# A change to a kernel

A Trainium2 kernel in raw Bass. Each change is traced through the code before it is run; then its result is given, and at the end why.

## The inputs

From the reference program:

~~~python
D_MODEL = 1024
BATCH = 1
SEQ = 256
DEPTH = 2
N_MIXERS = 2
N_POOL_GROUPS = 4
POOL_GROUP = D_MODEL // N_POOL_GROUPS
POOL_WINDOWS = (2, 4, 8, 16)
N_HEADS = 16
QK_NOPE = 64
QK_ROPE = 32
V_HEAD = 64
Q_LORA = D_MODEL // 4
KV_LORA = D_MODEL // 8
ROPE_THETA = 10000.0
D_FF = 11 * D_MODEL // 4
Q_BLOCK = 128
EPS = 1e-6
N_MOD = 9
N_POOL_LAYERS = (DEPTH + 1) // 2
N_MLA_LAYERS = DEPTH // 2
ATTN_SCALE = (QK_NOPE + QK_ROPE) ** -0.5
DEPTH_2 = 1
CONV_DIM = 512
CONV_WIDTH = 3
NSA_HEADS = 8
NSA_KV_GROUPS = 2
NSA_HPG = NSA_HEADS // NSA_KV_GROUPS
NSA_HEAD_DIM = 64
NSA_DIM = NSA_HEADS * NSA_HEAD_DIM
CMP_LEN = 32
CMP_STRIDE = 16
CMP_HIDDEN = 256
SLC_LEN = 64
SLC_TOPN = 8
SLC_FORCE_BONUS = 1e6
WINDOW = 512
NSA_QBLOCK = 64
GDN_HEADS = 4
GDN_HEAD_DIM = 128
GDN_DIM = GDN_HEADS * GDN_HEAD_DIM
GDN_CONV = 4
GDN_CHUNK = 64
N_BRANCH = 3
BRANCH_DIM = 512
D_IN = 3 * CONV_DIM + NSA_DIM + 6 * NSA_KV_GROUPS * NSA_HEAD_DIM + 3 * NSA_HEADS + 4 * GDN_DIM + 2 * GDN_HEADS
def setup_inputs(seed=0):
    out = dict(first_inputs(seed))
    for name, value in second_inputs(seed + 1).items():
        if name != "x":
            out[name + "_2"] = value
    return out
def setup_inputs(seed=0):
    import zlib
    import numpy as np
    out = dict(_drawn_inputs(seed))
    spreads = {}
    factors = {'pool_b': 3.349,
     'mla_q_norm': 4.126,
     'norm_mix_2': 5.455,
     'nsa_qk_gain_2': 57.127,
     'cmp_pe_2': 64.0,
     'gdn_a_log_2': 3.159,
     'gdn_out_gain_2': 64.0,
     'b_gate_2': 24.499,
     'norm_ffn_2': 19.041,
     'b_router_group_2': 26.766,
     'b_router_expert_2': 57.524,
     'cmp_w1_2': 3.42,
     'cmp_w2_2': 3.11}
    for name, (base, spread) in spreads.items():
        noise = np.random.default_rng([zlib.crc32(name.encode()), seed]).standard_normal(out[name].shape)
        drawn = base * np.exp(spread * noise) if base else spread * noise
        out[name] = __import__('jax').numpy.asarray(drawn.astype(out[name].dtype))
    for name, factor in factors.items():
        out[name] = (out[name] * factor).astype(out[name].dtype)
    return out
~~~

## The kernel

This version passes the check below. Parts that the changes do not touch are left out, as marked.

~~~python
from contextlib import ExitStack
import concourse.bass as bass
from concourse import mybir
F32 = mybir.dt.float32
F32R = mybir.dt.float32r
ALU = mybir.AluOpType
ACT = mybir.ActivationFunctionType
AX = mybir.AxisListType
P = 128
S = 256
D = 1024
KT = D // P
TT = S // P
SLOT = KT * P
CHUNK = 3 * SLOT
RING = 6
EARLY = 3
EPS = 1e-6
DEPTH = 2
NF = 2816 // P
# ... lines 21 to 29 left out
CAP = 64
ADA = [6, 18, 18, 6]
# ... lines 32 to 34 left out
BASE = {}
# ... lines 36 to 39 left out
    BASE[_n] = _at
    _at += _c
NCHUNK = _at
# ... lines 43 to 53 left out
def build(nc, stream, cols_d, ident_d, x_d, masks_d, out_d):
    ctx = ExitStack()
    with ctx:
        def sb(name, shape):
            return ctx.enter_context(nc.sbuf_tensor(name, shape, F32))
        names = {}
        def sem(name):
            if name not in names:
                names[name] = ctx.enter_context(nc.semaphore(name))
            return names[name]
        ring = sb("ring", [P, RING, CHUNK])
# ... lines 65 to 70 left out
        cst = sb("cst", [P, 3 * P + CAP + 32])
        most = ctx.enter_context(nc.sbuf_tensor("most", [1, 1], mybir.dt.int32))
        mod = sb("mod", [P, DEPTH, 72])
        modA = sb("modA", [P, DEPTH, 3, KT])
        modC = sb("modC", [P, DEPTH, 3, KT])
        silc = sb("silc", [P, KT])
# ... lines 77 to 81 left out
        psA = ctx.enter_context(nc.psum_tensor("psA", [P, 4, 512], F32))
        psG = ctx.enter_context(nc.psum_tensor("psG", [P, 2, 512], F32))
        psS = ctx.enter_context(nc.psum_tensor("psS", [P, 2, 512], F32))
        ident, ones, before = cst[:, 0:P], cst[:, P:2 * P], cst[:, 2 * P:3 * P]
        iota = cst[:, 3 * P:3 * P + CAP]
        fold = cst[:, 3 * P + CAP:3 * P + CAP + 32]
# ... lines 88 to 94 left out
        def chunk(n, a=0, b=CHUNK):
            return ring[:, n % RING, a:b]
        Y, SQ = tiles(0, 2), tiles(2, 2)
        ADW = blk(23, 2)[:, 0:12 * P].rearrange("p (m n) -> p m n", m=12)
        ADN = blk(25)[:, 0:6 * P].rearrange("p (m n) -> p m n", m=6)
        ADR = blk(23)
# ... lines 101 to 105 left out
        WG = [part(4 + 4 * b, 4).rearrange("p (h n) -> p h n", h=2) for b in range(2)]
# ... lines 107 to 111 left out
        chunk_used, h_ready, x_ready = sem("chunk_used"), sem("h_ready"), sem("x_ready")
        full = [sem(f"chunk_full{j}") for j in range(RING)]
        def arrived(eng, n, i=0):
            if isinstance(i, int):
                eng.wait_ge(full[(n + i) % RING], 16 * ((n + i) // RING + 1))
            else:
                eng.wait_ge(full[n % RING], i * 16 // RING + 16 * (n // RING + 1))
        def take_over(eng, stage):
            arrived(eng, BASE[stage] - 1 + RING)
# ... lines 121 to 123 left out
            def link(self, ins, name=None):
                name = name or self.name
                self.n[name] = self.n.get(name, 0) + 1
                ins.then_inc(sem(name), 1)
                self.eng.wait_ge(sem(name), self.n[name])
# ... lines 129 to 132 left out
        def pre_cols(n):
            if n < 6:
                i, s = divmod(n, 3)
                return (lambda k: modA[:, i, s, k:k + 1]), (lambda k: mod[:, i, 24 * s + k:24 * s + k + 1])
            name = "norm_mix" if n == 6 else "norm_ffn"
            return (lambda k: col(name, k)), None
        block = ctx.enter_context(nc.Block())
        @block.sync
# ... lines 141 to 152 stand in the diff
                    sp.dma_start(ring[:, j, :], stream[bass.ds(i + j, 1), :, :].rearrange("o p n -> (o p) n")).then_inc(full[j], 16)
            for n in range(whole, NCHUNK):
                sp.wait_ge(chunk_used, n + 1 - RING)
                sp.dma_start(ring[:, n % RING, :], stream[n, :, :]).then_inc(full[n % RING], 16)
            for b in range(4):
                sp.wait_ge(x_ready, 4 * 8 + b + 1)
                sp.dma_start(out_d[:, 2 * b:2 * b + 2, :], X[:, 2 * b:2 * b + 2, :]).then_inc(sem("out_written"), 16)
            sp.wait_ge(sem("out_written"), 64)
# ... lines 161 to 261 left out
        SP_ = {n: i + 1 for i, n in enumerate(["cmp1", "fold", "w2", "sums", "vturn", "qrow", "krow"])}
        SA = {n: i + 1 for i, n in enumerate(["hpart", "qsq", "hid", "ksq", "kcsq", "root"])}
        SD = {n: i + 1 for i, n in enumerate(["bl", "kvc", "rr", "vg", "uq", "ready"])}
# ... lines 265 to 278 left out
        def _(pe):
            def mm(out, lhsT, rhs, start, stop):
                return nc.tensor.matmul(out, lhsT, rhs, start=start, stop=stop, skip_group_check=True)
            pe.wait_ge(sem("cst_in"), 16)
            def ada(g0, wide, g=0):
                pe.wait_ge(sem("ada_step"), g * 16 + (16 * (g0 - 1) + (8 if wide else 16)))
                src, m0, n = (ADW, 0, 12) if wide else (ADN, 12, 6)
                for m in range(n):
                    at = psS[:, 1, m0 + m:m0 + m + 1] if isinstance(g, int) else \
# ... lines 288 to 311 stand in the diff
                              SQ[:, k, 64 * g:64 * g + 64], start=first, stop=final)
                return last
            def spread(n, post):
                pe.wait_ge(sem("norm_inv"), norm_at(n, post) + 1)
                for g in range(4):
                    last = mm(norm_rows(post)[:, 64 * g:64 * g + 64], ident[:, 32 * g:32 * g + 1].to_broadcast([P, P]),
                              RC, start=(g == 0), stop=True)
                last.then_inc(sem("norm_row"), 1)
# ... lines 320 to 325 left out
            def pre_norm(n):
                pre_sums(n)
                spread(n, False)
            def post_norm(n):
                for i, k in enumerate((0, 1, 2, 3, 4, 5, 6, 7) if n == 1 else (0, 1, 2, 3, 6, 7, 4, 5)):
# ... lines 331 to 336 left out
                spread(n, True)
            def ffn(t0, nf, layer, na=0, g0=0):
                def gate_up(i, f):
                    t = t0 + f
                    pe.wait_ge(sem("lo_gu"), i + (t + 1))
                    if t >= 2:
                        pe.wait_ge(sem("act_ready"), i + (t - 1))
                    for u in range(2):
                        out = psG[:, t % 2, u * S:(u + 1) * S]
                        w = WG[f % 2][:, :, u * SLOT:(u + 1) * SLOT]
# ... lines 347 to 353 left out
                def down(i, f, first=False, final=False):
                    t = t0 + f
                    pe.wait_ge(sem("lo_dn"), i + (t + 1))
                    pe.wait_ge(sem("act_ready"), i + (t + 1))
                    for m in range(KT):
                        for g, h in ((1, 0), (0, 1), (0, 0)):
                            last = mm(psA[:, m // 2, (m % 2) * S:(m % 2 + 1) * S],
                                      WD[f % 3][:, g, m * P:(m + 1) * P], AP[:, t % 2, h, :],
                                      start=(first and m % 2 == 0 and g == 1), stop=final and g == h == 0)
                    last.then_inc(sem("down_done"), 1)
                def first_gate_up():
                    w = WG[0]
# ... lines 366 to 372 stand in the diff
                    for k in range(KT):
                        pe.wait_ge(sem("h_hi"), 8 * layer + k + 1)
                        for u in range(2):
                            term(u, 0, 0, k)
# ... lines 377 to 391 stand in the diff
                if na:
                    with pe.Fori(0, na // RING) as g:
                        i = g * RING
                        for j in range(RING):
                            if j == 4:
# ... lines 397 to 400 left out
                if na < whole:
                    with pe.Fori(na, whole, RING) as i:
                        for j in range(RING):
# ... lines 404 to 409 left out
            def pool():
                c = BASE["pool"]
                arrived(pe, c)
                take_over(pe, "pool")
                for m in range(KT):
                    g, dt = divmod(m, 2)
                    pe.wait_ge(sem("pooled"), g + 1)
                    for k in range(2):
                        a = (g * 4 + dt * 2 + k) * P
                        last = mm(psA[:, m // 2, (m % 2) * S:(m % 2 + 1) * S], chunk(c, a, a + P),
                                  SQ[:, 2 * g + k, :], start=(m % 2 == 0 and k == 0),
                                  stop=(k == 1))
                last.then_inc(chunk_used, 1)
            def mla():
# ... lines 424 to 496 left out
                mm(psS[:, 0, 0:S], ones, LSQ[:, 0, :], start=True, stop=True).then_inc(sem("mla_sum"), 1)
# ... lines 498 to 503 left out
                pe.sem_inc(chunk_used, 1)
# ... lines 505 to 521 left out
                for u in range(HEADS):
                    j = (u + 3) // 2
                    if u % 2 == 1 and j < HEADS // 2:
                        pe.wait_ge(sem("mla_kvout"), 8)
                        pe.wait_ge(sem("mla_q"), j)
                        if j in (2, 6):
                            pe.sem_inc(chunk_used, 1)
# ... lines 529 to 536 left out
                pe.sem_inc(chunk_used, 1)
                for m in range(KT):
# ... lines 539 to 544 left out
                    if s == 2 or m == KT - 1:
                        last.then_inc(chunk_used, 1)
            def hybrid():
# ... lines 548 to 557 left out
                def fill(s):
                    what, r, m = kind(s)
                    bank, a, n = slot_bank(s)
# ... lines 561 to 594 left out
                    if chunk_ends(s):
                        pe.sem_inc(chunk_used, 1)
# ... lines 597 to 603 left out
                def spread(out, rows, n, t):
                    return mm(out, ident[0:n, t:t + 1].to_broadcast([n, P]), rows, start=True, stop=True)
# ... lines 606 to 771 left out
                pe.sem_inc(chunk_used, 3)
# ... lines 773 to 872 left out
                for m in range(KT):
# ... lines 874 to 879 left out
                    if s == 2:
                        last.then_inc(chunk_used, 1)
                last.then_inc(sem("hyb_acc"), 1)
            def router():
# ... lines 884 to 890 left out
                last.then_inc(chunk_used, 1)
# ... lines 892 to 899 left out
                mm(psS[:, 0, E:2 * E], ones, ASG[:, 0, :], start=False, stop=True).then_inc(sem("rt_cnt"), 1)
                pe.wait_ge(sem("rt_max1"), 1)
                nc.tensor.transpose(psS[0:1, 0, 256:256 + P], blk(22)[:, 128:129], ident).then_inc(sem("rt_max1t"), 1)
# ... lines 903 to 919 left out
            def half_used(r, p, g, ins):
                if p or not isinstance(r, int) or g < 48 - 6 * EARLY:
                    ins.then_inc(chunk_used, 1)
            def sparse():
# ... lines 924 to 975 left out
                def scatter(r, p, final=False):
                    pe.wait_ge(sem("sp_ys"), r * 12 + 2 * (p + 1))
                    first = isinstance(r, int) and p == 0
# ... lines 979 to 1005 left out
            def dense():
                t0 = 4 * NF
# ... lines 1008 to 1021 left out
                def step(r, p):
# ... lines 1023 to 1025 left out
                    for j in range(8):
                        e, f = divmod(j, FE)
                        pe.wait_ge(sem("act_ready"), r * 24 + (n + j - 1))
                        for u in range(2):
                            for k in range(KT):
                                last = mm(psG[:, j % 2, u * S:(u + 1) * S],
# ... lines 1032 to 1035 left out
                    pe.sem_inc(chunk_used, 5)
                    for h in range(2):
                        for f in range(FE):
                            for e in range(2):
# ... lines 1040 to 1042 left out
                                for m in range(4 * h, 4 * h + 4):
                                    first = isinstance(r, int) and p == 0 and e == f == 0 and m % 2 == 0
                                    last = mm(psA[:, m // 2, (m % 2) * S:(m % 2 + 1) * S],
                                              pair_half(r, p, g, (m % 4) * P, P), HD[:, e * FE + f, :],
                                              start=first, stop=(e == 1 and f == FE - 1))
                                if g % 6 == 5:
                                    half_used(r, p, g, last)
                step(0, 0)
                with pe.Fori(0, 5) as r:
                    for j in range(3):
                        step(r, 1 + j)
                pe.wait_ge(chunk_used, NCHUNK)
# ... lines 1055 to 1069 stand in the diff
            pool()
            post_norm(1)
            pre_norm(2)
            ffn(NF, NF, 1, ADA[2], 4)
            post_norm(2)
            pre_norm(3)
            ffn(2 * NF, NF, 2, ADA[3], 7)
# ... lines 1077 to 1081 left out
            ffn(3 * NF, NF, 3)
# ... lines 1083 to 1095 left out
        def _(ac):
# ... lines 1097 to 1100 left out
            def weight_parts(i, j, c, t, f):
                arrived(ac, c, j)
                if f >= 2:
                    ac.wait_ge(sem("down_done"), i + (t - 1))
                A(WG[f % 2][:, 0, :], chunk(c, 0, 2 * SLOT), ACT.Copy).then_inc(sem("hi_gu"), 1)
                A(WD[f % 3][:, 0, :], chunk(c, 2 * SLOT, CHUNK), ACT.Copy).then_inc(sem("hi_dn"), 1)
# ... lines 1107 to 1109 left out
            def high_gate_up(c):
                arrived(ac, c)
                A(WG[0][:, 0, :], chunk(c, 0, 2 * SLOT), ACT.Copy).then_inc(sem("hi_gu"), 1)
            def high_down(c):
                A(WD[0][:, 0, :], chunk(c, 2 * SLOT, CHUNK), ACT.Copy).then_inc(sem("hi_dn"), 1)
            def pre_norm(n, layer=None):
                for b in range(4):
                    ac.wait_ge(x_ready, 4 * n + b + 1)
                    A(SQ[:, 2 * b:2 * b + 2, :], X[:, 2 * b:2 * b + 2, :], ACT.Square).then_inc(sem("pre_sq"), 1)
# ... lines 1119 to 1135 stand in the diff
                if n != 1:
                    ac.wait_ge(*done)
                for b in range(4 if n == 1 else 3):
                    if n == 1:
                        ac.wait_ge(sem("y_ready"), b + 1)
                    y = Y[:, 2 * b:2 * b + 2, :].rearrange("p k s -> p (k s)") if n == 1 else psA[:, b, :]
# ... lines 1142 to 1145 left out
                if n != 1:
                    for k in range(2, 6):
                        last = A(Y[:, k, :], psA[:, k // 2, (k % 2) * S:(k % 2 + 1) * S], ACT.Copy,
# ... lines 1149 to 1151 left out
                if layer is not None:
                    high_gate_up(BASE[f"ffn{layer}"])
            def silu(i, t):
# ... lines 1155 to 1157 left out
                A(sg[:, t % 2, :], psG[:, t % 2, 0:S], ACT.Silu).then_inc(sem("silu_ready"), 1)
            def ffn(c0, t0, nf, na=0):
                def one(i, f):
                    silu(i, t0 + f)
                    ac.wait_ge(sem("hidden"), i + (t0 + f + 1))
                    A(AP[:, f % 2, 0, :], act[:, f % 2, :], ACT.Copy).then_inc(sem("hidden_hi"), 1)
# ... lines 1164 to 1178 left out
            def mla():
# ... lines 1180 to 1182 left out
                A(KR, psA[:, 1, 0:S], ACT.Copy).then_inc(sem("mla_sq"), 1)
# ... lines 1184 to 1194 left out
                for b in range(4):
                    ac.wait_ge(sem("mla_kv"), b + 1)
                    A(KH[0:64, 4 * b:4 * b + 4:2, :], psA[0:64, b, :].rearrange("p (a s) -> p a s", a=2),
                      ACT.Copy).then_inc(sem("mla_kvout"), 1)
# ... lines 1199 to 1217 left out
                for u in range(HEADS):
# ... lines 1219 to 1223 left out
                    A(PTB[:, u % 4, :], psG[:, u % 2, :], ACT.Copy).then_inc(sem("mla_pt"), 1)
                    if (u % 2 == 0 and u) or u == HEADS - 1:
                        p = (u + 1) // 2 - 1 if u == HEADS - 1 else u // 2 - 1
                        ac.wait_ge(sem("mla_pv"), p + 1)
                        A(MO[:, p, :], psS[:, 1, 0:S], ACT.Copy).then_inc(sem("mla_o"), 1)
            def hybrid():
# ... lines 1230 to 1235 left out
                def high(s):
                    c, a = slot_at(s)
                    arrived(ac, c)
                    A(WS[s % 3][:, 0, :], chunk(c, a, a + SLOT), ACT.Copy).then_inc(sem("slot_hi"), 1)
# ... lines 1240 to 1245 left out
                def tick(s):
# ... lines 1247 to 1252 left out
                    if s in (5, 11):
                        dst, src = UK[:, s // 3 - 1:s // 3 + 1, :], pair(s)
                        A(dst[0:64], src[0:64], ACT.Copy)
                        A(dst[64:P, :, 0:S - 1], src[64:P, :, 1:S], ACT.Copy).then_inc(sem("u_act"), 1)
                    elif s in (17, 19):
                        A(UZ[:, s - 17:s - 15, :], pair(s), ACT.Silu).then_inc(sem("u_act"), 1)
                    elif s in (33, 35):
                        A(UQ[:, s - 33:s - 31, :], pair(s), ACT.Copy).then_inc(sem("u_act"), 1)
                    elif s in (37, 39):
                        A(UKV[:, s - 37:s - 35, :], pair(s), ACT.Copy).then_inc(sem("u_act"), 1)
# ... lines 1263 to 1265 left out
                    elif s in (24, 26, 30, 32):
                        t = (24, 26, 30, 32).index(s)
                        ac.wait_ge(sem("ya_ready"), t + 1)
                        A(BM[0][0][:, t, :], CY, ACT.Copy).then_inc(sem("branch_hi"), 1)
# ... lines 1270 to 1275 left out
                for k in range(KT):
                    ac.wait_ge(h_ready, 8 * 6 + k + 1)
                    A(HY[:, 0, k, :], H[:, k, :], ACT.Copy).then_inc(sem("hy_hi"), 1)
# ... lines 1279 to 1320 left out
                for lev in range(1, 7):
                    for y in range(2):
                        ac.wait_ge(sem("gdn_p1"), 2 * lev - 1 + y)
                        A(blk(16)[:, 512 * y:512 * y + 512], psA[:, y, :], ACT.Copy).then_inc(sem("gdn_p1out"), 1)
# ... lines 1325 to 1367 left out
                A(BM[2][0], YG, ACT.Copy).then_inc(sem("branch_hi"), 1)
# ... lines 1369 to 1382 left out
                def copy(p):
# ... lines 1384 to 1388 left out
                    A(NPTB[p % 2][0:rows, 0:768].rearrange("p (g s) -> p g s", g=2)[:, :, 0:w],
                      psS[0:rows, 0:2, 0:w], ACT.Copy).then_inc(sem("nsa_pt"), 1)
                def outcome(t):
                    ac.wait_ge(sem("nsa_pv"), 3 * t + 3)
                    A(BM[1][0][:, t, :], psG[:, 1, 0:S], ACT.Copy).then_inc(sem("branch_hi"), 1)
# ... lines 1394 to 1409 left out
            def router():
                ac.wait_ge(sem("rt_htok"), 1)
                A(HTOK.rearrange("p t (b n) -> p (t b) n", b=2), psA[:, :, :], ACT.Copy).then_inc(sem("htok_out"), 1)
# ... lines 1413 to 1415 left out
            def sparse():
# ... lines 1417 to 1423 left out
                def outcome(r, p, h):
                    if h == 0:
                        ac.wait_ge(sem("sp_stout"), r * 2 + (p + 1))
                    first = isinstance(r, int) and p == 0
                    if h == 0 or first:
                        ac.wait_ge(sem("sp_dn"), r * 2 + (h + 1 if first else p + 2))
                    else:
                        ac.wait_ge(chunk_used, r * 16 + (BASE["moe"] + 8 * (p + 1) - EARLY))
                    A(YS[:, 0, h * 512:(h + 1) * 512], psG[:, h, :], ACT.Copy, scale=GSL[:, p % 2:p % 2 + 1])\
                        .then_inc(sem("sp_yh"), 1)
                def step(r, p):
# ... lines 1435 to 1437 left out
                    A(HT.rearrange("p f s -> p (f s)"), psS[:, 0, :], ACT.Copy).then_inc(sem("sp_htout"), 1)
# ... lines 1439 to 1450 left out
            def dense():
                for j in range(NP):
                    ac.wait_ge(sem("dn_ps"), j + 1)
                    A(GB[:, j * 512:(j + 1) * 512], psG[:, j % 2, :], ACT.Copy).then_inc(sem("dn_bc"), 1)
# ... lines 1455 to 1458 left out
            A(silc[:, :], col("c", 0, 8), ACT.Silu).then_inc(sem("silc_ready"), 1)
# ... lines 1460 to 1492 left out
        def _(ve):
# ... lines 1494 to 1496 left out
            def ada(g0, c, j, g=0):
                arrived(ve, c, g * (2 * RING))
                if j in (0, 4):
                    ve.wait_ge(sem("ada_sum"), g * 2 + (2 * g0 - 1 + (j == 4)))
                out, n, k0, per = (ADW, 12, 2 * j, 2) if j < 4 else (ADN, 6, 4 * (j - 4), 4)
                w = chunk(c).rearrange("p (k m n) -> p k m n", k=per, m=n)
                for q in range(per):
                    k = k0 + q
                    step = 16 * (g0 - 1) + (0 if j < 4 else 8) + k
                    if k == 0:
                        ins = V.tensor_scalar(out, w[:, q], silc[:, 0:1], None, ALU.mult)
                    else:
                        ve.wait_ge(sem("ada_step"), g * 16 + step)
                        ins = V.scalar_tensor_tensor(out, w[:, q], silc[:, k:k + 1], out, ALU.mult, ALU.add)
                    ins.then_inc(sem("ada_step"), 1)
                ve.wait_ge(sem("ada_step"), g * 16 + (step + 1))
                ve.sem_inc(chunk_used, 1)
            def weight_parts(i, c, t, f):
                ve.wait_ge(sem("hi_gu"), i + (t + 1))
                V.tensor_tensor(WG[f % 2][:, 1, :], chunk(c, 0, 2 * SLOT), WG[f % 2][:, 0, :],
                                ALU.subtract).then_inc(sem("lo_gu"), 1)
                ve.wait_ge(sem("hi_dn"), i + (t + 1))
                V.tensor_tensor(WD[f % 3][:, 1, :], chunk(c, 2 * SLOT, CHUNK), WD[f % 3][:, 0, :],
                                ALU.subtract).then_inc(sem("lo_dn"), 1)
                ve.wait_ge(sem("lo_gu"), i + (t + 1))
# ... lines 1522 to 1528 stand in the diff
                        end = 24 * s + 8 * q + 8
                        if a < end <= a + n:
                            link(V.scalar_tensor_tensor(out[:, layer, s, :], mod[:, layer, end - 8:end], 1.0,
                                                        col("norm_g", 48 * layer + 16 * s + 8 * (q - 1), 8),
                                                        ALU.add, ALU.mult))
                            if q == 2 and s != 1:
                                link(V.tensor_scalar(out[:, layer, s, :], out[:, layer, s, :], 0.5, None, ALU.mult))
# ... lines 1536 to 1542 left out
                V.reciprocal(RC, RC).then_inc(sem("norm_inv"), 1)
            def inverse_there(n, post):
                ve.wait_ge(sem("norm_row"), norm_at(n, post) + 1)
            def low_first(layer):
                ve.wait_ge(sem("hi_gu"), NF * layer + 1)
                V.tensor_tensor(WG[0][:, 1, 0:SLOT], chunk(BASE[f"ffn{layer}"], 0, SLOT), WG[0][:, 0, 0:SLOT],
# ... lines 1549 to 1556 stand in the diff
                ve.wait_ge(sem("lo_first"), layer + 1)
                ve.wait_ge(sem("lo_dn"), NF * layer + 1)
                ve.sem_inc(chunk_used, 1)
            def pre_norm(n, layer=None):
                if layer is not None and n:
                    low_first(layer)
# ... lines 1563 to 1567 left out
                if layer is not None or shift is None:
# ... lines 1569 to 1571 left out
                else:
                    for b in range(2):
                        link(V.tensor_tensor(H[:, 4 * b:4 * b + 4, :], X[:, 4 * b:4 * b + 4, :],
                                             rows[:, None, :].to_broadcast([P, 4, S]), ALU.mult))
# ... lines 1576 to 1580 left out
                if layer is not None:
                    for k in range(KT):
                        ve.wait_ge(sem("h_hi"), 8 * layer + k + 1)
                        V.scalar_tensor_tensor(HP[:, 1, k, :], H[:, k, :], shift(k), HP[:, 0, k, :],
                                               ALU.add, ALU.subtract).then_inc(sem("h_lo"), 1)
# ... lines 1586 to 1624 left out
            def ffn(c0, t0, nf, na=0, g0=0):
                def hidden(i, f):
                    ve.wait_ge(sem("silu_ready"), i + (t0 + f + 1))
                    V.tensor_tensor(act[:, f % 2, :], sg[:, f % 2, :], psG[:, f % 2, S:2 * S],
                                    ALU.mult).then_inc(sem("hidden"), 1)
                def low(i, f):
                    ve.wait_ge(sem("hidden_hi"), i + (t0 + f + 1))
                    V.tensor_tensor(AP[:, f % 2, 1, :], act[:, f % 2, :], AP[:, f % 2, 0, :],
                                    ALU.subtract).then_inc(sem("act_ready"), 1)
# ... lines 1634 to 1709 left out
            def pool():
# ... lines 1711 to 1725 left out
                for g in range(4):
# ... lines 1727 to 1730 left out
                    V.tensor_tensor(SQ[:, 2 * g:2 * g + 2, :], SQ[:, 2 * g:2 * g + 2, :], H[:, 2 * g:2 * g + 2, :],
                                    ALU.subtract).then_inc(sem("pooled"), 1)
                ve.wait_ge(chunk_used, c + 1)
# ... lines 1734 to 1787 left out
            def hybrid():
# ... lines 1789 to 1797 left out
                def low(s):
                    c, a = slot_at(s)
                    ve.wait_ge(sem("slot_hi"), s + 1)
                    V.tensor_tensor(WS[s % 3][:, 1, :], chunk(c, a, a + SLOT), WS[s % 3][:, 0, :],
                                    ALU.subtract).then_inc(sem("slot_lo"), 1)
# ... lines 1803 to 1820 left out
                def short_conv(s):
# ... lines 1822 to 1834 left out
                    else:
                        ins = V.tensor_tensor(CY, CC, x, ALU.mult)
                        evac(s, ins)
                        ve.sem_inc(sem("ya_ready"), 1)
# ... lines 1839 to 1891 left out
                row = banks(psA, 0)
# ... lines 1893 to 1950 left out
                V.tensor_tensor(TMT, idb, TMT, ALU.subtract).then_inc(sem("gdn_t"), 1)
# ... lines 1952 to 1958 left out
                for lev in range(1, 7):
# ... lines 1960 to 1963 left out
                    for y in range(2):
                        ve.wait_ge(sem("gdn_r"), 4 * lev - 3 + y)
                        V.tensor_tensor(TM[:, 4 * y:4 * y + 4, :], TM[:, 4 * y:4 * y + 4, :],
                                        psA[:, 2 + y, :].rearrange("p (u s) -> p u s", u=4),
                                        ALU.subtract).then_inc(sem("gdn_t"), 1)
# ... lines 1969 to 2006 left out
                V.tensor_tensor(BM[2][1], YG, BM[2][0], ALU.subtract).then_inc(sem("branch_lo"), 1)
# ... lines 2008 to 2073 left out
            def router():
# ... lines 2075 to 2092 left out
                ve.wait_ge(chunk_used, BASE["out"] + 3)
# ... lines 2094 to 2124 left out
                link(V.tensor_tensor(O1, O1, Z[:, 3].to_broadcast([P, 2, 32]), ALU.mult))
                link(V.tensor_tensor(O2, O2, Z[:, 4].to_broadcast([P, 2, 32]), ALU.mult))
# ... lines 2127 to 2135 left out
            ve.wait_ge(sem("cols_in"), 16)
            link(V.memset(st[:, :], 0.0))
            V.memset(ONE8[:, 7:8], 1.0)
            V.memset(HALVES[0:64, 10:11], 1.0)
            V.memset(HALVES[64:P, 11:12], 1.0)
            ve.wait_ge(sem("x_in"), 16)
# ... lines 2142 to 2149 stand in the diff
            post_norm(0, (sem("down_done"), NF + 1), 0, 0)
            pre_norm(1)
            ve.wait_ge(h_ready, 16)
            pool()
            post_norm(1, None, 0, 1)
            pre_norm(2, 1)
            ffn(BASE["ffn1"], NF, NF, ADA[2], 4)
            ve.wait_ge(sem("ada_sum"), 14)
            mod_out(1, 0, 54)
            post_norm(2, (sem("down_done"), 2 * NF + 1), 0, 2)
            pre_norm(3, 2)
            ffn(BASE["ffn2"], 2 * NF, NF, ADA[3], 7)
            ve.wait_ge(sem("ada_sum"), 16)
            mod_out(1, 54, 18)
# ... lines 2164 to 2166 left out
            post_norm(4, (chunk_used, BASE["mla"] + 7), 1, 1)
            pre_norm(5, 3)
            ffn(BASE["ffn3"], 3 * NF, NF)
# ... lines 2170 to 2177 left out
            with ve.Else():
                dense()
            for b in range(4):
                ve.wait_ge(sem("moe_acc"), b + 1)
                V.tensor_tensor(X[:, 2 * b:2 * b + 2, :], X[:, 2 * b:2 * b + 2, :],
# ... lines 2183 to 2188 stand in the diff
                last = nc.gpsimd.memset(BL[y][:, :, :, NCMP:16].rearrange("p l g c -> p (l g) c"), 0.0)
            last.then_inc(sem("kv_clear"), 1)
            def block_mask(a):
                return MK[:, a:a + P][:, None, :].to_broadcast([P, NU, P])
            po.wait_ge(sem("msk_in"), 16)
            po.wait_ge(sem("gdn_dve"), GD["decl"])
            nc.gpsimd.tensor_tensor(DL0, DECL, block_mask(M_LOW), ALU.mult).then_inc(sem("gdn_x"), 1)
            po.wait_ge(sem("gdn_act"), GA["declt"])
            nc.gpsimd.tensor_tensor(DL0T, DECLT, block_mask(M_UPP), ALU.mult).then_inc(sem("gdn_x"), 1)
            for lev in range(1, 7):
                if lev == 1:
                    po.wait_ge(sem("gdn_dve"), GD["lt"])
                else:
                    po.wait_ge(sem("gdn_p1"), 2 * (lev - 1))
                nc.gpsimd.tensor_tensor(XMT, LT, block_mask(M_UPP + lev * P), ALU.mult).then_inc(sem("gdn_x"), 1)
def _slots(w):
    import numpy as np
    k, m = w.shape
    w = w.reshape(k // P, P, m // P, P).transpose(2, 1, 0, 3)
    return [np.ascontiguousarray(w[i]).reshape(P, -1) for i in range(m // P)]
def _pack_stream(a):
    import numpy as np
    out = np.zeros((NCHUNK + EARLY, P, CHUNK), np.float32)
    def put(name, parts, at=0):
        c, w = BASE[name], at
        for p in parts:
            n = p.shape[1]
            while n:
                q, o = divmod(w, CHUNK)
                k = min(n, CHUNK - o)
                out[c + q, :p.shape[0], o:o + k] = p[:, p.shape[1] - n:p.shape[1] - n + k]
                w, n = w + k, n - k
    ada = np.concatenate([a["ada_w"][0], a["ada_w"][1]], axis=1).reshape(KT, P, 8, 18 * P)
    wide, narrow = ada[..., :12 * P], ada[..., 12 * P:]
    wide = wide.reshape(4, 2, P, 8, 12 * P).transpose(3, 0, 2, 1, 4).reshape(8, 4, P, CHUNK)
# ... lines 2224 to 2229 stand in the diff
            out[BASE[f"ffn{j}"] + 2 + 2 * t] = ada[a0 + t]
    for j in range(4):
        w_in, w_out = a["ffn_w_in"][j // 2, j % 2], a["ffn_w_out"][j // 2, j % 2]
        up = w_in.reshape(KT, P, 2, NF, P)
        at = [BASE[f"ffn{j}"] + ffn_pos(f, ADA[j + 1] if j < 3 else 0) for f in range(NF)]
        both = up.transpose(3, 1, 2, 0, 4).reshape(NF, P, 2 * SLOT)
        out[at] = np.concatenate([both, w_out.reshape(NF, P, SLOT)], axis=2)
    pw = a["pool_w"][0].reshape(4, 2, P, 2, P).transpose(2, 0, 3, 1, 4).reshape(P, 2048)
    t = np.arange(S)
    inv = np.stack([1.0 / (np.clip(t + w // 2, 0, S) - np.clip(t - w // 2, 0, S)) for w in (2, 4, 8, 16)])
    put("pool", [pw, np.broadcast_to(inv.astype(np.float32).reshape(1, -1), (P, 1024))])
    w = a["mla_w_in"][0]
    w = np.concatenate([w[:, 256:384]] + [w[:, 384:416]] * 4 + [w[:, :256]], axis=1)
    turned = np.concatenate([np.arange(16, 32), np.arange(16)])
    uq = np.zeros((P, HEADS, 2, P), np.float32)
    for h in range(HEADS):
        wq = a["mla_w_uq"][0][:, h, :]
        plain, rope = wq[:, :64], [wq[:, 64:], wq[:, 64 + turned]]
        wq = np.concatenate([plain] + rope if h % 2 == 0 else rope + [plain], axis=1)
        uq[:, h] = wq.reshape(2, P, P).transpose(1, 0, 2)
    uk = a["mla_w_uk"][0].reshape(P, SLOT)
    uv = a["mla_w_uv"][0].reshape(P, SLOT)
# ... lines 2252 to 2256 left out
    plain, rope = np.ones((64, S)), [cos[:32], sin[:32] * sign]
# ... lines 2258 to 2379 left out
~~~

## The check

Each version is built for the chip and then run in the instruction-level simulator with its race detector on. The run must end, and the outputs must be finite and agree with the reference within bounds. A version can fail by a data race, a semaphore race, a deadlock, NaN or inf, wrong values, a read of memory that it has not written, or a refusal by the build. The simulator fills memory that was never written with NaN and refuses most reads of bytes that still belong to an earlier tile.

## Change 1, to the kernel above

~~~diff
--- before.py
+++ after.py
@@ -141,12 +141,19 @@
         def _(sp):
             sp.dma_start(cols[:, :], cols_d).then_inc(sem("cols_in"), 16)
             sp.dma_start(cst[:, :], ident_d).then_inc(sem("cst_in"), 16)
-            for j in range(RING):
+            for j in range(RING - 1):
                 sp.dma_start(ring[:, j, :], stream[j, :, :]).then_inc(full[j], 16)
                 if j == 2:
                     sp.dma_start(X[:, :, :], x_d).then_inc(sem("x_in"), 16)
+            sp.dma_start(ring[:, RING - 1, 0:SLOT], stream[RING - 1, :, 0:SLOT]).then_inc(sem("mod_in"), 16)
+            for n in range(RING, 2 * RING):
+                sp.wait_ge(chunk_used, n + 1 - RING)
+                sp.dma_start(ring[:, n % RING, :], stream[n, :, :]).then_inc(full[n % RING], 16)
+                if n == RING:
+                    sp.dma_start(ring[:, RING - 1, SLOT:CHUNK], stream[RING - 1, :, SLOT:CHUNK])\
+                        .then_inc(full[RING - 1], 16)
             whole = NCHUNK // RING * RING
-            with sp.Fori(1, NCHUNK // RING) as r:
+            with sp.Fori(2, NCHUNK // RING) as r:
                 i = r * RING
                 for j in range(RING):
                     sp.wait_ge(chunk_used, i + (j + 1 - RING))
@@ -288,24 +295,49 @@
                         psS[:, 1, bass.ds(g * 18 + (m0 + m), 1)]
                     last = mm(at, src[:, m, :], ones[:, 0:1], start=True, stop=True)
                 last.then_inc(sem("ada_sum"), 1)
+            def idle(n):
+                for _ in range(n):
+                    mm(psG[:, 1, 0:S], ones, cst[:, 0:S], start=True, stop=True)
+            def row(at, k, rhs, start, stop):
+                return mm(at, silc[:, k:k + 1].to_broadcast([P, 32]), rhs, start=start, stop=stop)
             def first_ada(j):
-                arrived(pe, j)
-                per, k0, w, bank = (2, 2 * j, 512, 0) if j < 4 else (4, 4 * (j - 4), 256, 1)
-                for q in range(per):
-                    for i in range(3):
-                        last = mm(psA[32 * i:32 * i + 32, bank, 0:w],
-                                  silc[:, k0 + q:k0 + q + 1].to_broadcast([P, 32]),
-                                  chunk(j, (3 * q + i) * w, (3 * q + i + 1) * w),
-                                  start=(k0 + q == 0), stop=(k0 + q == KT - 1))
+                if j == 5:
+                    pe.wait_ge(sem("mod_in"), 16)
+                else:
+                    arrived(pe, j)
+                if j < 4:
+                    for k in (2 * j, 2 * j + 1):
+                        for i in range(3):
+                            a = (3 * (k % 2) + i) * 512
+                            last = row(psA[32 * i:32 * i + 32, 0, :], k, chunk(j, a, a + 512), k == 0, k == KT - 1)
+                else:
+                    for q, k in enumerate(range(6) if j == 4 else (6, 7)):
+                        for i in range(2):
+                            a = (2 * q + i) * S
+                            last = row(psA[32 * i:32 * i + 32, 1, 0:S], k, chunk(j, a, a + S), k == 0, k == KT - 1)
+                last.then_inc(sem("mod_sum") if j == 5 else chunk_used, 1)
+            def rest_ada():
+                arrived(pe, 5)
+                for q in range(2):
+                    for i in range(4):
+                        a = SLOT + (2 * i + q) * S
+                        last = row(psA[32 * i:32 * i + 32, 2, 0:S], 2 * i + q, chunk(5, a, a + S), q == 0, q == 1)
                 last.then_inc(chunk_used, 1)
             def turn_ada(wide):
                 pe.wait_ge(sem("ada_row"), 1 if wide else 2)
-                m0, n, per, at = (0, 12, 4, 0) if wide else (12, 6, 2, 512)
+                m0, n, per, at = (0, 12, 4, 0) if wide else (12, 4, 2, 512)
                 for m in range(n):
                     i, o = m // per, at + (m % per) * P
-                    last = mm(psS[:, 1, m0 + m:m0 + m + 1], ADR[0:96, o:o + P], ident[0:96, 32 * i:32 * i + 1],
+                    r = 96 if wide else 64
+                    last = mm(psS[:, 1, m0 + m:m0 + m + 1], ADR[0:r, o:o + P], ident[0:r, 32 * i:32 * i + 1],
                               start=True, stop=True)
                 last.then_inc(sem("ada_sum"), 1)
+            def turn_rest():
+                pe.wait_ge(sem("ada_row"), 3)
+                for m in range(2):
+                    last = mm(psS[:, 1, 16 + m:17 + m], ADR[:, 768 + m * P:768 + (m + 1) * P], fold[:, 0:1],
+                              start=True, stop=True)
+                last.then_inc(sem("ada_rest"), 1)
             def squares(k, post, first, final):
                 for g in range(4):
                     last = mm(psS[32 * g:32 * g + 32, 0 if post else 1, 0:64], ones[:, 0:32],
@@ -366,7 +398,7 @@
                     def term(u, g, h, k):
                         return mm(psG[:, t0 % 2, u * S:(u + 1) * S], w[:, g, u * SLOT + k * P:u * SLOT + (k + 1) * P],
                                   HP[:, h, k, :], start=(u == 0 and k == 0 and g == h == 0),
-                                  stop=(k == KT - 1 and (g, h) == ((0, 1) if u == 0 else (1, 0))))
+                                  stop=(k == KT - 1 and (g, h) == ((0, 1) if u == 0 or layer == 0 else (1, 0))))
                     pe.wait_ge(sem("hi_gu"), t0 + 1)
                     if t0 >= 2:
                         pe.wait_ge(sem("act_ready"), t0 - 1)
@@ -377,15 +409,22 @@
                     pe.wait_ge(sem("lo_first"), layer + 1)
                     for k in range(KT):
                         term(0, 1, 0, k)
+                    if layer == 0:
+                        pe.wait_ge(sem("lo_up"), 1)
+                        for k in range(KT):
+                            term(1, 1, 0, k)
                     for k in range(KT):
                         pe.wait_ge(sem("h_lo"), 8 * layer + k + 1)
                         for u in range(2):
-                            term(u, 0, 1, k)
-                    pe.wait_ge(sem("lo_gu"), t0 + 1)
-                    for k in range(KT):
-                        last = term(1, 1, 0, k)
+                            last = term(u, 0, 1, k)
+                    if layer:
+                        pe.wait_ge(sem("lo_gu"), t0 + 1)
+                        for k in range(KT):
+                            last = term(1, 1, 0, k)
                     last.then_inc(sem("gu_ready"), 1)
                 first_gate_up()
+                if layer == 0:
+                    turn_rest()
                 gate_up(0, 1)
                 down(0, 0, first=True)
                 whole = (nf - 2) // RING * RING
@@ -1055,15 +1094,21 @@
                 pe.sem_inc(sem("moe_acc"), 4)
             pe.sem_inc(sem("down_done"), 1)
             pe.wait_ge(sem("silc_ready"), 1)
+            idle(10)
             for j in range(4):
                 first_ada(j)
+                if j < 2:
+                    idle(3)
                 if j == 2:
                     pre_sums(0)
+                    idle(2)
+            spread(0, False)
+            idle(1)
+            first_ada(4)
+            first_ada(5)
             turn_ada(True)
-            for j in range(4, 6):
-                first_ada(j)
-            spread(0, False)
             turn_ada(False)
+            rest_ada()
             ffn(0, NF, 0, ADA[1], 1)
             post_norm(0)
             pre_norm(1)
@@ -1119,17 +1164,22 @@
                 ac.wait_ge(sem("pre_sum"), n + 1)
                 norm_root(False)
                 if n == 0:
-                    for j, w in ((3, 512), (5, 256)):
-                        ac.wait_ge(chunk_used, j + 1)
-                        A(ADR[0:96, 512 * (j // 4):512 * (j // 4) + w], psA[0:96, j // 4, 0:w], ACT.Copy)\
-                            .then_inc(sem("ada_row"), 1)
+                    ac.wait_ge(chunk_used, 4)
+                    A(ADR[0:96, 0:512], psA[0:96, 0, :], ACT.Copy).then_inc(sem("ada_row"), 1)
+                    ac.wait_ge(sem("mod_sum"), 1)
+                    A(ADR[0:64, 512:768], psA[0:64, 1, 0:S], ACT.Copy).then_inc(sem("ada_row"), 1)
                     high_gate_up(BASE["ffn0"])
                 if layer is not None:
-                    high_down(BASE[f"ffn{layer}"])
+                    if layer:
+                        high_down(BASE[f"ffn{layer}"])
                     shift = pre_cols(n)[1]
                     for k in range(KT):
                         ac.wait_ge(h_ready, 8 * n + k + 1)
                         A(HP[:, 0, k, :], H[:, k, :], ACT.Identity, bias=shift(k)).then_inc(sem("h_hi"), 1)
+                    if n == 0:
+                        high_down(BASE["ffn0"])
+                        ac.wait_ge(chunk_used, 6)
+                        A(ADR[:, 768:1024], psA[:, 2, 0:S], ACT.Copy).then_inc(sem("ada_row"), 1)
                     weight_parts(0, 0, BASE[f"ffn{layer}"] + 1, NF * layer + 1, 1)
             def post_norm(n, done, i, s, layer=None):
                 A(st[:, 470:471], eps[:, 0:1], ACT.Sqrt)
@@ -1522,7 +1572,7 @@
                 ve.wait_ge(sem("lo_dn"), i + (t + 1))
                 ve.sem_inc(chunk_used, 1)
             def mod_out(layer, a, n):
-                link(V.tensor_tensor(mod[:, layer, a:a + n], psS[:, 1, 0:n],
+                link(V.tensor_tensor(mod[:, layer, a:a + n], psS[:, 1, (16 if n == 2 else 0):(18 if n == 2 else n)],
                                      col("ada_b", 72 * layer + a, n), ALU.add))
                 for s in range(3):
                     for q, out in ((1, modA), (2, modC)):
@@ -1549,8 +1599,13 @@
                                 ALU.subtract).then_inc(sem("lo_first"), 1)
             def low_second(layer):
                 c = BASE[f"ffn{layer}"]
-                V.tensor_tensor(WG[0][:, 1, SLOT:2 * SLOT], chunk(c, SLOT, 2 * SLOT), WG[0][:, 0, SLOT:2 * SLOT],
-                                ALU.subtract).then_inc(sem("lo_gu"), 1)
+                if layer == 0:
+                    ve.wait_ge(sem("lo_up"), 1)
+                    ve.sem_inc(sem("lo_gu"), 1)
+                    ve.wait_ge(chunk_used, 6)
+                else:
+                    V.tensor_tensor(WG[0][:, 1, SLOT:2 * SLOT], chunk(c, SLOT, 2 * SLOT), WG[0][:, 0, SLOT:2 * SLOT],
+                                    ALU.subtract).then_inc(sem("lo_gu"), 1)
                 ve.wait_ge(sem("hi_dn"), NF * layer + 1)
                 V.tensor_tensor(WD[0][:, 1, :], chunk(c, 2 * SLOT, CHUNK), WD[0][:, 0, :],
                                 ALU.subtract).then_inc(sem("lo_dn"), 1)
@@ -2142,8 +2197,10 @@
             ve.sem_inc(x_ready, 4)
             inverse(0, False)
             ve.wait_ge(sem("ada_sum"), 2)
-            mod_out(0, 0, 18)
+            mod_out(0, 0, 16)
             pre_norm(0, 0)
+            ve.wait_ge(sem("ada_rest"), 1)
+            mod_out(0, 16, 2)
             ffn(BASE["ffn0"], 0, NF, ADA[1], 1)
             ve.wait_ge(sem("ada_sum"), 8)
             mod_out(0, 18, 54)
@@ -2183,6 +2240,10 @@
                                 psA[:, b, :].rearrange("p (a s) -> p a s", a=2), ALU.add).then_inc(x_ready, 1)
         @block.gpsimd
         def _(po):
+            c = BASE["ffn0"]
+            po.wait_ge(sem("hi_gu"), 1)
+            nc.gpsimd.tensor_tensor(WG[0][:, 1, SLOT:2 * SLOT], chunk(c, SLOT, 2 * SLOT), WG[0][:, 0, SLOT:2 * SLOT],
+                                    ALU.subtract).then_inc(sem("lo_up"), 1)
             po.wait_ge(sem("gdn_act"), GA["gt"])
             po.wait_ge(sem("hy_lo"), KT)
             for y in range(2):
@@ -2224,6 +2285,9 @@
     narrow = narrow.reshape(2, 4, P, 8, 6 * P).transpose(3, 0, 2, 1, 4).reshape(8, 2, P, CHUNK)
     ada = np.concatenate([wide, narrow], axis=1).reshape(48, P, CHUNK)
     out[0:ADA[0]] = ada[0:ADA[0]]
+    first = np.concatenate([a["ada_w"][0][:, 12 * P:16 * P].reshape(KT, P, 4 * P).transpose(1, 0, 2).reshape(P, -1),
+                            a["ada_w"][0][:, 16 * P:18 * P].reshape(KT, P, 2 * P).transpose(1, 0, 2).reshape(P, -1)], axis=1)
+    out[4:6] = first.reshape(P, 2, CHUNK).transpose(1, 0, 2)
     for j in range(3):
         a0 = sum(ADA[:j + 1])
         for t in range(ADA[j + 1]):
~~~

### Trace

1. The hunks, in order.
   - sync: chunk 5 loads in two DMAs, `mod_in` (columns 0:1024) and `full[5]` (1024:3072). Chunks 6 to 11 are peeled and `Fori` starts at 2.
   - PE helpers: `idle` (psG bank 1), a rewritten `first_ada`, `rest_ada` (psA bank 2), a narrower `turn_ada`, and `turn_rest` (psS bank 1, columns 16:18).
   - ffn: `stop` and term order change for layer 0; `turn_rest` is called after `first_gate_up`.
   - PE start sequence is reordered.
   - ACT: `ada_row` copies change, `high_down` moves later, and there is a third copy into ADR[:, 768:1024].
   - VectorE: `mod_out` slice, `low_second` for layer 0, and a split `mod_out(0, 0, 16)` / `mod_out(0, 16, 2)`.
   - GpSimd: one subtract with `lo_up`.
   - Host: `out[4:6]` is repacked.

2. Do packing and reading agree? `first` is 8·512 + 8·256 = 6144 columns, which is two chunks. Chunk 4 holds k = 0..5 at 512 each; `first_ada(4)` reads (2q+i)·256, ending at 11·256+256 = 3072. Chunk 5 holds k = 6, 7 in 0:1024; `first_ada(5)` ends at 3·256+256 = 1024, exactly the `mod_in` part. `rest_ada` reads 1024+(2i+q)·256 for k = 2i+q, ending at 3072. All indices match.

3. Can `full[5]` be met by the wrong increment? `arrived(pe, 5)` wants 16, and the remainder DMA gives it. Chunk 11 is the next one on that slot, issued after `sp.wait_ge(chunk_used, 6)`. PE increments run: `first_ada(0..4)` give 1..5, `first_ada(5)` goes to `mod_sum`, and `rest_ada` gives 6. VectorE's seventh follows its own `ve.wait_ge(chunk_used, 6)`. So chunk 11 starts only after PE consumed the 16 and read both halves. The Trainium skill warns that two in-flight DMAs sharing a semaphore can satisfy a wait early; here they never overlap. `Fori(2, ...)` continues at n = 12 with wait 7. Closed.

4. Is there a cycle at the start? `spread(0)` needs `norm_inv`, which needs `norm_root`, which needs `pre_sums(0)`, already issued. ACT then waits `chunk_used` 4, reached by j = 3, and `mod_sum`, raised before either `turn_ada`. Chunk 6 needs only `chunk_used` 1. `rest_ada` needs the remainder, issued right after chunk 6. VectorE gets `ada_sum` 2 from the two turns and proceeds to `h_ready`. No cycle.

5. Does moving `high_down` create one? `low_second(0)` waits for `hi_dn` 1, which ACT now raises after all eight `h_hi`. Those need `h_ready`. The call place of `low_second` is left out. The old PE order consumed `h_lo` before `lo_gu`, which suggests that it follows the `h_lo` loop; VectorE's printed `h_lo` loop itself waits on every `h_hi`. No printed line shows a cycle.

6. psA bank 2: `rest_ada` writes four quadrants, each with start at q = 0. ACT reads after `chunk_used` 6. `down(0, 0, first=True)` rewrites that bank, but PE passes `turn_rest`, which waits `ada_row` 3, first. ACT copies of banks 0 and 1 can overlap PE writes only to other banks. The skill's bank × quadrant collision rule is respected.

7. psS bank 1: `turn_ada(True)` waits `ada_row` 1, after `norm_root` has read the sums there. `turn_rest` follows `first_gate_up`, which waited for all `h_lo`, so VectorE has left its first `mod_out` and the norm rows. `mod_out(0, 16, 2)` waits `ada_rest` and links; later `ada` matmuls need `ada_step`, which VectorE raises only after that. ADW overlays ADR from blk 23, and VectorE's ADW writes also follow `ada_rest`, hence PE's reading of ADR. ADR up to column 1024 needs a block of 1024; `blk(16)[:, 512 * y:512 * y + 512]` with y = 1 indicates that width.

8. Could `idle` strike `norm_rows`? It writes psG[:, 1, 0:256], and `idle(1)` comes right after `spread(0)`. The location of `norm_rows` is left out. Psum sums for the norm live in psS, and psG bank 0 cannot hold rows read while `first_gate_up` fills it. No printed reader touches psG bank 1 before `gate_up(0, 1)`.

9. The modulation: `mod_out(0, 0, 16)` covers end 16, so modA is made. `mod_out(0, 16, 2)` has 16 < end ≤ 18, no hit. `mod_out(0, 18, 54)` hits end 24 and uses mod 16:24, with 16:18 written by then. The slice for n = 2 is 16:18, matching `turn_rest`. Does `fold[:, 0:1]` sum rows 0, 32, 64 and 96? Its contents are left out; a [P, 32] matrix named fold, beside four 32-row groups, fits, since every row in a quadrant is the same copy.

10. GpSimd subtract: operands are SBUF only, so the skill's ban on PSUM is respected. It waits `hi_gu` 1, hence ACT's write of WG[0][:, 0] and chunk 6's arrival. PE waits `lo_up` before term (1, 1, 0). VectorE waits `lo_up` before `lo_gu` and before freeing chunk 6, so the reload of slot 0 follows GpSimd's read. `lo_gu` still counts to 1, and `gate_up(0, 1)` needs 2 from `weight_parts`.

11. Term flags for layer 0: the last terms are (g, h) = (0, 1) for both u, matching `stop`; bank start is still only u = 0, k = 0, and `gu_ready` rides the last matmul. `WD[0]` is written later but `down` waits `lo_dn` 1.

12. Weighing: no certain fault is found. The riskiest new access is the split chunk 5 with the reload of its slot, closed by `sp.wait_ge(chunk_used, n + 1 - RING)` at n = 11 and the increment on `rest_ada`'s last matmul. What remains open are the unseen `norm_rows`, `fold` and the place of `low_second`. The forecast is a pass.

Verdict before the run: it passes the check (chance of passing: 80 in 100).

### Result

The version passed the check. It also gave the right result on a Trainium2 chip.

## Why change 1 passed

A near version failed with a semaphore race:

~~~text
SemaphoreRace: DVE (I-11842) increments semaphore 100:chunk_used from 6 to 7 and is not ordered after SP (I-74)'s wait for it >= 6, which can be met by PE (I-289) (incremented it to 6) and also by this update: on hardware the wait may pass after either.
~~~

From that version to this one:

~~~diff
--- before.py
+++ after.py
@@ -1603,4 +1603,5 @@
                     ve.wait_ge(sem("lo_up"), 1)
                     ve.sem_inc(sem("lo_gu"), 1)
+                    ve.wait_ge(chunk_used, 6)
                 else:
                     V.tensor_tensor(WG[0][:, 1, SLOT:2 * SLOT], chunk(c, SLOT, 2 * SLOT), WG[0][:, 0, SLOT:2 * SLOT],
~~~

The weak point is `chunk_used` at 6. It tells SP that chunk 5 has been read, so chunk 11 may overwrite slot 5 (n = 11: `sp.wait_ge(chunk_used, n + 1 - RING)`). `first_ada(0)` to `first_ada(4)` give 1 to 5, `first_ada(5)` raises `mod_sum` instead, and the sixth comes from `rest_ada`, after both parts of chunk 5 are read.

VectorE also raises this semaphore, at the end of `low_second(0)`. Its other waits on other engines there, `lo_up` and `hi_dn`, do not depend on `rest_ada`: ACT runs `high_down(BASE["ffn0"])` before its own `ac.wait_ge(chunk_used, 6)`. Only VectorE's `ve.wait_ge(chunk_used, 6)` makes its increment the seventh.

The near version lacks only that line. Its message names the DVE increment from 6 to 7 (likely the `ve.sem_inc(chunk_used, 1)` in `low_second`), SP's wait for 6, and PE's increment to 6 (likely `rest_ada`'s). In the recorded run PE came first, but either could supply the sixth. Were VectorE first, chunk 11 could overwrite slot 5 before `rest_ada` had read it; not run on the chip.

The deciding rule is in the message: a counting wait must not be satisfiable by an increment other than those it stands for, so any such increment must be ordered after them or after the wait. The passing version ran correctly on the chip.

The trace in hindsight. The forecast was right. Step 3 decided it: it counted PE's six increments and named VectorE's `ve.wait_ge(chunk_used, 6)` before the seventh. Step 12 credits SP's wait and `rest_ada`'s increment without repeating that line, though step 3 has it. Step 5 rested on the unseen call of `low_second`, step 8 on the unseen place of `norm_rows`, and step 9 on the unseen contents of `fold`. The pass and the correct chip result settle those doubts for this version: no deadlock, no reported conflict, and values within bounds.

To carry over. When a change moves a late increment of a shared counting semaphore, list every engine that raises it, and check that none can supply the awaited count before the reader whose release that count stands for.
